# A change to a kernel

A Trainium2 kernel in raw Bass. Each change is traced through the code before it is run; then its result is given, and at the end why.

## The inputs

From the reference program:

~~~python
D_MODEL = 2048
BATCH = 1
SEQ = 256
DEPTH = 1
SGU_WIDTH = D_MODEL // 2
SGU_CHUNK = 128
SGU_GROUPS = 8
SGU_GROUP_DIM = SGU_WIDTH // SGU_GROUPS
HY_WIDTH = D_MODEL // 2
HY_ORDER = 2
HY_SHORT = 3
HY_EMB = 33
HY_BANDS = (HY_EMB - 1) // 2
HY_FILTER_HIDDEN = 64
HY_DIRS = 2
HY_DECAY_TARGET = 1e-2
HY_FAST_DECAY = 0.3
HY_SLOW_DECAY = 1.5
HY_FILTER_INIT_SCALE = 0.05
N_BRANCHES = 2
D_FF = 4 * D_MODEL
IN_WIDTH = 2 * SGU_WIDTH + (HY_ORDER + 1) * HY_WIDTH + N_BRANCHES * D_MODEL
N_MOD = 6
DEEPNORM_ALPHA = (2.0 * DEPTH) ** 0.25
DEEPNORM_BETA = (8.0 * DEPTH) ** -0.25
LN_EPS = 1e-5
DEPTH_2 = 2
PLE_DIM = 256
POOL_EXPAND = 2
E_POOL = POOL_EXPAND * D_MODEL
POOL_WINDOWS = (2, 4, 8, 16)
N_POOL_GROUPS = len(POOL_WINDOWS)
G_POOL = E_POOL // N_POOL_GROUPS
N_HEADS = D_MODEL // 128
Q_RANK = 512
KV_RANK = 512
NOPE_DIM = 128
ROPE_DIM = 64
V_DIM = 128
QK_DIM = NOPE_DIM + ROPE_DIM
E_MLA = N_HEADS * V_DIM
ROPE_THETA = 10000.0
Q_BLOCK = 128
NEG_INF = -1e30
def setup_inputs(seed=0):
    out = dict(first_inputs(seed))
    for name, value in second_inputs(seed + 1).items():
        if name != "x":
            out[name + "_2"] = value
    return out
def setup_inputs(seed=0):
    import zlib
    import numpy as np
    out = dict(_drawn_inputs(seed))
    spreads = {}
    factors = {'b_ada': 4.589,
     'b_in': 8.0,
     'sgu_ln_g': 8.0,
     'sgu_ln_b': 8.0,
     'sgu_b': 8.0,
     'hy_conv_b': 8.0,
     'hy_w1': 5.372,
     'hy_b1': 8.0,
     'hy_w2': 4.528,
     'hy_b2': 8.0,
     'hy_freq': 8.0,
     'hy_w3': 4.513,
     'b_o': 4.278,
     'b_m1': 8.0,
     'b_m2': 3.976,
     'post_norm_2': 2.74,
     'pool_scale_2': 3.306,
     'mla_q_norm_2': 5.577,
     'mla_kv_norm_2': 3.804,
     'ple_norm_2': 23.172}
    for name, (base, spread) in spreads.items():
        noise = np.random.default_rng([zlib.crc32(name.encode()), seed]).standard_normal(out[name].shape)
        drawn = base * np.exp(spread * noise) if base else spread * noise
        out[name] = __import__('jax').numpy.asarray(drawn.astype(out[name].dtype))
    for name, factor in factors.items():
        out[name] = (out[name] * factor).astype(out[name].dtype)
    return out
~~~

## The kernel

This version passes the check below. Parts that the changes do not touch are left out, as marked.

~~~python
from contextlib import ExitStack
import math
import numpy as np
import concourse.bass as bass
from concourse import mybir
from concourse.alu_op_type import AluOpType as ALU
F32 = mybir.dt.float32
F32R = mybir.dt.float32r
I32 = mybir.dt.int32
ACT = mybir.ActivationFunctionType
AX = mybir.AxisListType
ds = bass.ds
P = 128
S = 256
D = 2048
KT = D // P
W1 = D // 2
FF = 4 * D
CH = 512
# ... lines 20 to 26 left out
NOPE, ROPE, VD = 128, 64, 128
# ... lines 28 to 30 left out
HID = 64
# ... lines 32 to 39 left out
def tables():
# ... lines 41 to 44 left out
    tokens = np.concatenate([np.arange(0, S, 2), np.arange(1, S, 2)])
    freqs = np.concatenate([np.arange(P), S - 1 - np.arange(P)])
    forward = [tab[tokens][:, freqs] for tab in (cos_tf, -sin_tf)]
# ... lines 48 to 52 left out
    feats = np.concatenate([lin, np.cos(band * omega), -np.sin(band * omega)], axis=1).T[:, tokens]
    deltas = np.abs(np.linspace(math.log(1e-2) / 1.5, math.log(1e-2) / 0.3, W1))[None, :]
    window = np.exp(-lin * deltas)[tokens]
    pool = np.stack([1.0 / np.minimum(np.arange(16) + 1, width) for width in WINDOWS])
    freq = (10000.0 ** (-np.arange(0, ROPE, 2, dtype=np.float32) / ROPE))[None, :]
    return {
        "k_dft": dft.astype(f32), "k_feats": feats.astype(f32), "k_window": window.astype(f32),
        "k_pool": pool.astype(f32), "k_freq": freq.astype(f32), "k_ident": np.eye(P, dtype=f32),
    }
A2 = [("wwa", "wwa")] * 2
# ... lines 63 to 69 stand in the diff
    ("proj0", 1, [("ww", "")]), ("gate0", 4, [("ww", "ww")]),
    ("mla_in", 1, W2), ("k_pe", 1, [("w", "")]), ("w_uq", 1, [("w", "")] * 6), ("w_ukv", 1, [("w", "")] * 8),
    ("mla_g", 1, [("ww", "ww")] * 4),
    ("w_out", 4, [("ww", "ww")]), ("proj1", 1, [("ww", "")]), ("gate1", 4, [("ww", "ww")]),
# ... lines 74 to 76 left out
class Stage:
    def __init__(self, kinds, parts, first, rounds, chunks):
# ... lines 79 to 84 left out
        self.columns = False
# ... lines 86 to 132 left out
def block_kernel(nc, a, out):
    ctx = ExitStack()
    ST = stages()
    def sem(name):
        return ctx.enter_context(nc.semaphore(name))
    ctx.enter_context(nc.sbuf_tensor("slab", [P, 207 * KB // 4], F32))
    def at(name, kb, shape, dt=F32):
        return nc.alloc_sbuf_tensor_at(name, [P, *shape], dt, offset=16512 + int(kb * KB))
# ... lines 141 to 147 left out
    ya_hi = at("ya_hi", 148, [W1 // P, S], F32R)
    ya_lo = at("ya_lo", 156, [W1 // P, S], F32R)
    acc = [at("ada_acc0", 112, [D]), at("ada_acc1", 120, [D])]
    group_acc = [at(f"group_acc{i}", 112 + 4 * i, [2 * CH]) for i in range(2)]
# ... lines 152 to 162 stand in the diff
    h_dif = at("h_dif", 172, [2, CH])
    h_sum = at("h_sum", 176, [2, CH])
    spec_out = [at(f"spec_out{i}", kb, [4, CH]) for i, kb in enumerate((180, 148, 72, 64))]
    part_u = at("part_u", 164, [2, CH])
    vu = at("vu", 140, [2, 2, W1])
    sgu_g = at("sgu_g", 156, [W1])
    sgu_b = at("sgu_b", 160, [W1])
# ... lines 170 to 243 left out
    ident = at("ident", 202, [P])
# ... lines 245 to 259 left out
    freq = at("freq", 189, [ROPE // 2])
# ... lines 261 to 268 left out
    fm_e = at("fm_e", 203.875, [2, KT])
    lat_ss = at("lat_ss", 206.875, [3, 4])
    sm_max = at("sm_max", 206.75, [4, 2])
# ... lines 272 to 279 stand in the diff
    fm_ps = [ps[:, 4 + 2 * g:6 + 2 * g, :].rearrange("p a (b s) -> p (a b) s", s=S) for g in range(2)]
    xT_ps = [ps[:, 2 * g:2 + 2 * g, :].rearrange("p a (b s) -> p (a b) s", s=S) for g in range(2)]
# ... lines 282 to 288 left out
    ada_added = sem("ada_added")
# ... lines 290 to 299 left out
    hidden_in = sem("hidden_in")
    w3_in = sem("w3_in")
# ... lines 302 to 312 left out
    hid_mm = sem("hid_mm")
    hid_red = sem("hid_red")
# ... lines 315 to 321 stand in the diff
    group_summed = sem("group_summed")
    mod_group = sem("mod_group")
# ... lines 324 to 417 left out
    ADA_COLS = [0, 1, 3, 2, 4, 5]
# ... lines 419 to 466 left out
    def _(sync):
        def load(st, i, j, src):
# ... lines 469 to 473 left out
            if not isinstance(used_a, int) or used_a > 0:
                wait_apart(sync, ada_added, used_a)
            if isinstance(src, tuple):
                n = UNIT // len(src)
                for e, part in enumerate(src):
                    dst = raw[slot][:, e * n:(e + 1) * n].rearrange("p (b n) -> p b n", b=part.shape[1])
                    sync.dma_start(dst, part).then_inc(raw_full[slot], 16)
# ... lines 481 to 484 left out
            dst = raw[slot][:, 0:size]
            if len(src.shape) == 3:
                dst = dst.rearrange("p (k n) -> p k n", k=src.shape[1])
            sync.dma_start(dst, src).then_inc(raw_full[slot], 16)
        def by_chunk(w, q, col, kts=4, width=CH):
            return w.rearrange("(k p) n -> p k n", p=P)[:, kts * q:kts * (q + 1), ds(col, width)]
        w_ada = a["w_ada"][0].rearrange("(k p) n -> p k n", p=P)
        def ada(n, block_n):
            col = ADA_COLS[block_n] * D
# ... lines 494 to 503 left out
        st = ST["first"]
# ... lines 505 to 518 left out
        st = ST["in_vu"]
# ... lines 520 to 542 left out
        st = ST["mix"]
        w = b = 0
        for j, kind in enumerate(st.pattern):
# ... lines 546 to 548 left out
            else:
                src = a["w_branch_a"][0] if w % 4 < 2 else a["w_branch_b"][0]
                load(st, 0, j, by_chunk(src, w % 2, w // 4 * CH))
                w += 1
        st = ST["w_o"]
# ... lines 554 to 592 left out
        st = ST["pool_g"]
        w_group = a["pool_w_group_2"][0].rearrange("g (k p) n -> p g k n", p=P)
        def pool_round(i):
            j = 0
            for c in range(2):
                for q in range(2):
                    src = w_group[:, ds(i, 1), 4 * q:4 * q + 4, c * CH:(c + 1) * CH].rearrange("p g k n -> p (g k) n")
# ... lines 600 to 612 left out
        st = ST["mla_in"]
# ... lines 614 to 640 left out
    def _(pool):
        steps = [0]
        def then(ins):
            steps[0] += 1
            ins.then_inc(g_step, 1)
            pool.wait_ge(g_step, steps[0])
# ... lines 647 to 651 left out
        def start_acc(b):
# ... lines 653 to 655 left out
            col = ADA_COLS[b] * D
            pool.dma_start(buf[0:1, :], a["b_ada"][:, col:col + D]).then_inc(acc_ready[ADA_ACC[b]], 16)
        matrices = [
# ... lines 659 to 669 stand in the diff
        pool.wait_ge(group_summed, 4)
        start_acc(3)
        pool.wait_ge(half_used, end(ST["in_vu"]))
        pool.dma_start(sgu_raw[:], a["sgu_w"][0].rearrange("g q p -> q g p")).then_inc(tables_in, 16)
        pool.dma_start(dft[:, 2:4], a["k_dft"][2:4].rearrange("m (t p) n -> p m t n", p=P)).then_inc(tables_in, 16)
        pool.wait_ge(half_used, chunk_end(ST["in_h"], 0, 0))
# ... lines 676 to 741 left out
    def _(pe):
        mm = nc.tensor.matmul
        def products(st, i, j, half, kt, hi, lo, banks, first, last, tiles=(0, 1)):
            slot = st.half_slot(j, half)
            pe.wait_ge(lo_split, st.half(i, j) + half + 1)
            for c in range(2):
# ... lines 748 to 750 left out
                for t in tiles:
                    bank = banks(c, t)
# ... lines 753 to 766 left out
        def chunk(st, i, c, m, m_static, hi, lo, kts=KT, middle=None):
# ... lines 768 to 779 left out
        def units(st, i, m, hi, lo, which, tiles=(0, 1), c=0, ready=None):
# ... lines 781 to 789 left out
        def split_units(st, i, m, hi, lo, which, c=0, ready=None):
# ... lines 791 to 793 left out
        def turned_chunk(st, m, g, turn_q, hi, lo, ahead=False):
# ... lines 795 to 853 left out
        def turn(g, src, q, slot=None):
# ... lines 855 to 857 left out
            for k in range(4):
                for t in range(2):
                    ins = nc.tensor.transpose(fm_ps[slot][:, k, t * P:(t + 1) * P],
                                              src[:, t, (4 * q + k) * P:(4 * q + k + 1) * P], ident[:])
            ins.then_inc(fm_full, 1)
        def turn_heads(g, q):
            pe.wait_ge(fm_empty, g - 1)
            for k in range(4):
                for t in range(2):
                    ins = nc.tensor.transpose(fm_ps[g % 2][:, k, t * P:(t + 1) * P],
                                              o_tm[:, 4 * q + k, t, :], ident[:])
            ins.then_inc(fm_full, 1)
        def ada_sum(b, bank):
            pe.wait_ge(ada_added, 16 * (b + 1))
            for k in range(KT):
                ins = mm(ps[:, bank, k:k + 1], acc[ADA_ACC[b]][:, k * P:(k + 1) * P], ones[:, 0:1],
                         start=True, stop=True)
            ins.then_inc(ada_summed, 1)
# ... lines 876 to 886 stand in the diff
            nc.tensor.transpose(ps[:, 3, P:2 * P], rows_b[:], ident[:])
            nc.tensor.transpose(ps[:, 3, 3 * P:3 * P + 120], rows_c[0:120, :], ident[0:120, 0:120])
            nc.tensor.transpose(ps[:, 3, 264:328], rows_d[0:64, :], ident[0:64, 0:64])
            pe.wait_ge(pos_ready, 1)
            nc.tensor.transpose(ps[:, 3, 2 * P:2 * P + 2], pos_f[0:2, :], ident[0:2, 0:2]).then_inc(setup_tr, 1)
        def turn_x(q):
# ... lines 893 to 897 left out
            for k in range(4):
                for t in range(2):
                    ins = nc.tensor.transpose(xT_ps[q % 2][:, k, t * P:(t + 1) * P],
                                              res[:, t, (4 * q + k) * P:(4 * q + k + 1) * P], ident[:])
            ins.then_inc(fm_full, 1)
        def filter_product(it, d):
            o, c = it // 2, it % 2
            if it == 1:
                pe.wait_ge(spec_copied, 1 + d)
            elif it > 1:
                pe.wait_ge(spec_copied, 2 * it + d)
# ... lines 909 to 921 stand in the diff
            for f in range(2):
                for t in range(2):
                    ins = mm(ps[:, spec_bank(it, m) + f, :], dft[:, m, t, f * P:(f + 1) * P],
                             (h_sum, h_dif)[m][:, t, :], start=t == 0, stop=t == 1)
            ins.then_inc(spec_mm, 1)
        def group_sum(q):
# ... lines 928 to 933 left out
            pe.wait_ge(ada_added, 8 * (q + 1))
            for n in range(8):
                ins = mm(ps[:, sum_bank(q), n:n + 1], group_acc[q % 2][:, n * P:(n + 1) * P], ones[:, 0:1],
                         start=True, stop=True)
            ins.then_inc(group_summed, 1)
        st = ST["first"]
# ... lines 940 to 943 left out
        def group_unit(q, c, first=None, last=None):
            group_half(q, c, 0, first, False if last is not None else None)
# ... lines 946 to 952 stand in the diff
        pe.wait_ge(matrices_in, 32)
# ... lines 954 to 960 stand in the diff
        turn_x(1)
        spectrum(1, 0)
# ... lines 963 to 995 left out
        st = ST["in_vu"]
# ... lines 997 to 999 left out
        st = ST["in_h"]
# ... lines 1001 to 1016 left out
        st = ST["in_h2"]
# ... lines 1018 to 1035 left out
        def forward(n):
# ... lines 1037 to 1042 left out
            for m in range(2):
                for t in range(2):
                    bank = ps[:, 4 + 2 * m + t, :]
# ... lines 1046 to 1049 left out
        def inverse(n):
            pe.wait_ge(hy_split, 2 * n + 2)
            for ct in range(4):
                part = slice(ct * P, (ct + 1) * P)
                bank = ps[:, 4 + ct // 2, ct % 2 * S:(ct % 2 + 1) * S]
# ... lines 1055 to 1060 left out
        st = ST["in_g"]
# ... lines 1062 to 1070 left out
        st = ST["mix"]
        pe.wait_ge(fm_empty, 6)
        for i in range(4):
# ... lines 1074 to 1076 left out
            if i == 1:
                pe.wait_ge(ada_added, 16 * 4)
# ... lines 1079 to 1087 left out
        st = ST["w_o"]
# ... lines 1089 to 1091 left out
        units(st, 0, 26, x_hi, x_lo, range(2), ready=mixed_turned)
        pe.wait_ge(mix_ready, 4)
        turn(11, mixed[1], 0)
        units(st, 0, 26, x_hi, x_lo, range(2, 4), ready=mixed_turned)
# ... lines 1096 to 1103 left out
        st = ST["m1a"]
# ... lines 1105 to 1120 left out
        st = ST["m2"]
        def m2_chunk(c, which, many=units):
# ... lines 1123 to 1128 left out
        pe.wait_ge(ada_added, 96)
# ... lines 1130 to 1137 left out
        st = ST["pool_u"]
# ... lines 1139 to 1169 left out
        st = ST["pool_out"]
# ... lines 1171 to 1176 left out
        for layer in range(2):
# ... lines 1178 to 1197 left out
        st = ST["mla_in"]
# ... lines 1199 to 1208 left out
        st = ST["k_pe"]
        pe.wait_ge(pair_empty, 87)
        for half in range(2):
            pe.wait_ge(lo_split, st.half(0, 0) + half + 1)
            slot = st.half_slot(0, half)
            for q in range(8):
                wh, wl = (w[slot][:, q * ROPE:(q + 1) * ROPE] for w in (w_hi, w_lo))
                k = 8 * half + q
                bank = ps[0:ROPE, 0, 0:S]
# ... lines 1218 to 1262 left out
        def head_score(h):
# ... lines 1264 to 1268 left out
            for t in range(2):
                keys = slice(0, (t + 1) * P)
                bank = ps[:, 5, t * P:(2 * t + 1) * P]
# ... lines 1272 to 1281 left out
        def head_value(h):
# ... lines 1283 to 1292 left out
            mm(ps[:, 7, P:2 * P], pt[:, 2], v[:, 1], start=False, stop=True).then_inc(o_mm, 1)
# ... lines 1294 to 1311 left out
        st = ST["mla_g"]
# ... lines 1313 to 1327 left out
        st = ST["w_out"]
# ... lines 1329 to 1344 left out
    def _(act):
        steps = [0]
        def then(ins):
            steps[0] += 1
            ins.then_inc(s_step, 1)
            act.wait_ge(s_step, steps[0])
# ... lines 1351 to 1361 left out
        def run_at(st, i, hooks):
            n = 0
            for j, kind in enumerate(st.pattern):
                for half in range(2 if kind == "w" else 0):
                    if n in hooks:
                        hooks[n]()
                    round_half(st, i, j, half)
                    n += 1
            if n in hooks:
                hooks[n]()
        def run(st, i, hook, before=None, tail=None):
# ... lines 1373 to 1388 left out
        def direct(g, hi, scale=None, slot=None):
            act.wait_ge(fm_full, g + 1)
            bank = fm_ps[g % 2 if slot is None else slot]
            if scale is None:
                ins = nc.scalar.copy(hi, bank)
            else:
                for k in range(4):
                    ins = nc.scalar.activation(hi[:, k], bank[:, k], ACT.Copy, scale=scale[:, k:k + 1])
            ins.then_inc(direct_hi, 1)
        def direct_affine(g, q, scale, bias):
# ... lines 1399 to 1401 left out
            for k in range(2):
                n = 4 * q + k
                ins = nc.scalar.activation(y_fm[q % 2][:, k], fm_ps[g % 2][:, k], ACT.Identity, scale=scale[:, n:n + 1],
                                           bias=bias[:, n:n + 1])
# ... lines 1406 to 1409 left out
        def affine(scale, bias, q):
            def read(k, o, i):
                n = 4 * q + k
                if bias is None:
                    return nc.scalar.activation(o, i, ACT.Copy, scale=scale[:, n:n + 1])
                return nc.scalar.activation(o, i, ACT.Identity, scale=scale[:, n:n + 1], bias=bias[:, n:n + 1])
            return read
        def rows(name):
# ... lines 1418 to 1426 stand in the diff
            (rows_b[0:32, :], rows("pool_scale_2")), (rows_b[32:36, :], rows("mla_q_norm_2")),
            (rows_b[36:40, :], rows("mla_kv_norm_2")), (rows_b[40:48, :], a["sgu_b"][0]),
            (rows_b[64:80, :], rows("ln1_g")), (rows_b[80:96, :], rows("ln1_b")),
            (rows_b[100:116, :], a["hy_skip"][0].rearrange("o (k p) -> (o k) p", p=P)),
            (rows_c[0:24, :], rows("b_in")[2 * W1 // P:5 * W1 // P]),
# ... lines 1432 to 1434 left out
            (freq[:], a["k_freq"][0].partition_broadcast(P)),
        ]
        assert len(vectors) == N_VECTORS
# ... lines 1438 to 1446 stand in the diff
        nc.scalar.activation(sig_c[:], ps[:, 4, 0:KT], ACT.Sigmoid).then_inc(c_sig, 1)
        act.wait_ge(rows_zeroed, 1)
        for dst, src in vectors[0:4]:
            act.dma_start(dst, src).then_inc(vectors_in, 16)
# ... lines 1451 to 1458 stand in the diff
            act.wait_ge(fm_full, q + 1)
            nc.scalar.copy(xT[:, 4 * q:4 * q + 4, :], xT_ps[q % 2]).then_inc(fm_empty, 1)
        def spectrum_out(it, m):
            act.wait_ge(spec_mm, 2 * it + m + 1)
            bank = spec_bank(it, m)
            nc.scalar.copy(spec_out[it][:, 2 * m:2 * m + 2], ps[:, bank:bank + 2, :]).then_inc(spec_copied, 1)
        def spectrum_store(it):
            act.wait_ge(spec_copied, 2 * it + 2)
            act.dma_start(spec_dram[it // 2, it % 2], spec_out[it][:].rearrange("p a n -> p (a n)")) \
                .then_inc(spec_stored[it], 16)
        def group_hi(q, half):
# ... lines 1470 to 1472 left out
            for k in (2 * half, 2 * half + 1):
                n = 4 * q + k
                ins = nc.scalar.activation(y_fm[q % 2][:, k], xT[:, n], ACT.Identity, scale=mod[:, 1, n:n + 1],
                                           bias=mod[:, 0, n:n + 1])
            ins.then_inc(h_scaled, 1)
            act.wait_ge(h_scaled, 2 * q + half + 1)
            part = slice(2 * half, 2 * half + 2)
            nc.scalar.copy(x_hi[:, 4 * q + 2 * half:4 * q + 2 * half + 2], y_fm[q % 2][:, part]) \
                .then_inc(fm_hi if half else h_hi, 1)
        st = ST["first"]
# ... lines 1483 to 1520 left out
        def gelu(n):
            act.wait_ge(pair_empty, n + 1)
            part = vu[:, n // 2, :, (n % 2) * CH:(n % 2 + 1) * CH]
            nc.scalar.activation(part, part, ACT.Gelu).then_inc(gelu_done, 1)
# ... lines 1525 to 1528 left out
        def round_dft(m):
            act.wait_ge(fm_lo, 4)
            if m:
# ... lines 1532 to 1538 stand in the diff
        def conv_center(n):
            act.wait_ge(half_used, chunk_end(ST["in_h"], n // 2, n % 2) if n < 4 else chunk_end(ST["in_h2"], 0, n - 4))
            act.wait_ge(pair_empty, 4 + n)
# ... lines 1542 to 1547 left out
            for ct in range(4):
                ins = nc.scalar.activation(z[:, ct], ps[:, 2 * (n % 2) + ct // 2, ct % 2 * S:(ct % 2 + 1) * S],
                                           ACT.Identity, bias=conv_column("z", n, ct))
            ins.then_inc(pair_empty, 1)
            act.wait_ge(pair_empty, 5 + n)
            for ct in range(4):
                ins = nc.scalar.activation(hy[n // 3][:, n % 3, ct], z[:, ct], ACT.Identity,
                                           scale=conv_column("w", n, ct, 1), bias=conv_column("b", n, ct))
            ins.then_inc(z_fm_ready, 1)
# ... lines 1557 to 1565 stand in the diff
                    round_dft(2)
                conv_center(n - 1)
            if n == 1:
                act.wait_ge(var_ready, 1)
                nc.scalar.activation(rstd[:, 0], rstd[:, 0], ACT.Sqrt).then_inc(std_ready, 1)
        st = ST["in_h"]
        for i in range(2):
            run(st, i, sgu_std)
        run(ST["in_h2"], 0, lambda i, c: conv_center(3 + c))
# ... lines 1575 to 1580 left out
        def in_g(i, c):
# ... lines 1582 to 1604 left out
        st = ST["in_g"]
# ... lines 1606 to 1625 left out
        def root_of_var(n):
            act.wait_ge(var_ready, n + 1)
            nc.scalar.activation(rstd[:, 0], mv[:, :, 1], ACT.Sqrt, bias=eps[:, 1:2]).then_inc(std_ready, 1)
        def relu2(n, c):
# ... lines 1630 to 1632 left out
            for k in range(4):
                ins = nc.scalar.activation(ff[:, ds(n * 4 + k, 1)], fm_ps[c][:, k:k + 1], ACT.Relu,
                                           bias=fm_a[:, ds(n * 4 + k, 1)])
# ... lines 1636 to 1704 left out
        def pool_sigmoid(i, c):
# ... lines 1706 to 1711 left out
            for t in range(2):
                ins = nc.scalar.activation(pool_gate[:, t], ps[:, 2 + t, :], ACT.Sigmoid,
                                           scale=rms[:, RMS_X2, 2, t:t + 1])
# ... lines 1715 to 1756 left out
        def gate_sigmoid(layer, c, tiles=(0, 1)):
# ... lines 1758 to 1766 left out
            for t in tiles:
                ins = nc.scalar.activation(gate_sig_tm[c % 2][:, t], pair_bank(m, t), ACT.Sigmoid,
                                           scale=rms[:, RMS_H[layer], 2, t:t + 1])
# ... lines 1770 to 1800 left out
        def rope_sines():
            act.wait_ge(angles, 1)
            for table in (rope_cos, rope_sin):
                nc.scalar.activation(table[:], table[:], ACT.Sin).then_inc(sines, 1)
# ... lines 1805 to 1859 left out
        def head_exp(h):
# ... lines 1861 to 1863 left out
            for t in range(2):
                blocks = slice(t, 2 * t + 1)
                nc.scalar.activation(prob[h % 2][:, blocks], score[h % 2][:, blocks], ACT.Exp,
                                     bias=sm_max[:, h % 4, t:t + 1], accum_out=sm_sum[:, h % 4, t:t + 1]) \
# ... lines 1868 to 1887 left out
        def mla_sigmoid(c):
# ... lines 1889 to 1892 left out
            for t in range(2):
                ins = nc.scalar.activation(mla_sig[c][:, t], pair_bank(m, t), ACT.Sigmoid,
                                           scale=rms[:, RMS_H2, 2, t:t + 1])
# ... lines 1896 to 1916 left out
    def _(dve):
        steps = [0]
        tt, tsc, stt = nc.vector.tensor_tensor, nc.vector.tensor_scalar, nc.vector.scalar_tensor_tensor
        def then(ins):
            steps[0] += 1
            ins.then_inc(v_step, 1)
            dve.wait_ge(v_step, steps[0])
        def rest_unit(st, i, j):
            for half in range(2):
                rest_half(st, i, j, half)
        def rest_half(st, i, j, half):
# ... lines 1928 to 1930 left out
            tt(by_ktile(st, w_lo[slot][:, 0:n]), raw_half(st, j, half),
               by_ktile(st, w_hi[slot][:, 0:n].bitcast(F32)), ALU.subtract).then_inc(lo_split, 1)
        def run_at(st, i, hooks, ada=None):
            n = n_a = 0
            for j, kind in enumerate(st.pattern):
                if kind == "a":
                    block_n, kk = ada(i, n_a)
                    add_ada(st, i, j, block_n, kk)
                    n_a += 1
                for half in range(2 if kind == "w" else 0):
                    if n in hooks:
                        hooks[n]()
                    rest_half(st, i, j, half)
                    n += 1
            if n in hooks:
                hooks[n]()
        def add_ada(st, i, j, block_n, kk):
            dve.wait_ge(raw_full[st.slot(j)], st.landed(i, j))
            done = st.before("a", i, j)
            if isinstance(done, int) and done % 16 == 0:
                dve.wait_ge(acc_ready[ADA_ACC[block_n]], 16 * ADA_NTH[block_n])
            if not isinstance(done, int) or done > 0:
                dve.wait_ge(ada_added, done)
            buf = acc[ADA_ACC[block_n]]
            stt(out=buf[:], in0=raw[st.slot(j)][:], scalar=cond[:, ds(kk, 1)], in1=buf[:], op0=ALU.mult,
                op1=ALU.add).then_inc(ada_added, 1)
        def run(st, i, hook, ada=None, before=None, tail=None):
# ... lines 1958 to 1975 left out
        def direct_rest(g, d, hi, lo, scale=None):
            dve.wait_ge(direct_hi, d + 1)
            bank = fm_ps[g % 2]
# ... lines 1979 to 1991 left out
        def vectors_turned():
# ... lines 1993 to 1998 left out
            tsc(fm_e[:, 1], ps[:, 3, 296 + KT:328], 1.0, None, ALU.add)
            nc.vector.tensor_copy(fm_b[:], ps[:, 3, P:2 * P]).then_inc(vectors_out, 1)
            dve.wait_ge(vectors_out, 1)
        def sine_arg(buf, n, k):
            then(tsc(n, buf, INV_2PI, MAGIC, ALU.mult, ALU.add))
            then(tsc(n, n, MAGIC, None, ALU.subtract))
            for c in TWO_PI:
                then(stt(out=buf, in0=n, scalar=-c, in1=buf, op0=ALU.mult, op1=ALU.add))
            return tsc(buf, buf, SIN_MAX, -SIN_MAX, ALU.min, ALU.max)
# ... lines 2008 to 2018 stand in the diff
                dve.wait_ge(spec_mm, 2 * it + d - 1)
            c, bank = it % 2, spec_bank(it, d)
# ... lines 2021 to 2032 stand in the diff
            then(sine_arg(rope_sin[:], ang_n[:], 0))
            then(tsc(rope_cos[:], rope_sin[:], math.pi / 2, None, ALU.add))
            sine_arg(rope_cos[:], ang_n[:], 0).then_inc(angles, 1)
        def add_first(q, u):
            st, j = ST["first"], group_ada(q, u)
            dve.wait_ge(raw_full[st.slot(j)], st.landed(0, j))
            if u:
                dve.wait_ge(ada_added, 8 * q + u)
            elif q >= 2:
                dve.wait_ge(group_summed, q - 1)
            buf = group_acc[q % 2]
            for e in range(2):
                part = raw[st.slot(j)][:, e * 2 * CH:(e + 1) * 2 * CH]
                gain = cond[:, 2 * u + e:2 * u + e + 1]
                if u + e == 0:
                    ins = tsc(buf[:], part, gain, None, ALU.mult)
                else:
                    ins = stt(out=buf[:], in0=part, scalar=gain, in1=buf[:], op0=ALU.mult, op1=ALU.add)
                if e == 0:
                    then(ins)
            ins.then_inc(ada_added, 1)
        def group_scale(q):
            dve.wait_ge(group_summed, q + 1)
            part = slice(4 * q, 4 * q + 4)
            tt(mod[:, 0:2, part], ps[:, sum_bank(q), 0:8].rearrange("p (b k) -> p b k", b=2), fm_e[:, :, part], ALU.add) \
                .then_inc(mod_group, 1)
        def group_lo(q, half):
            dve.wait_ge(fm_hi if half else h_hi, q + 1)
            part = slice(4 * q + 2 * half, 4 * q + 2 * half + 2)
            tt(x_lo[:, part], y_fm[q % 2][:, 2 * half:2 * half + 2], x_hi[:, part].bitcast(F32), ALU.subtract) \
                .then_inc(fm_lo if half else h_lo, 1)
        def group_rest(q, c):
            rest_unit(ST["first"], 0, group_weights(q, c))
        def group_start(q):
            add_first(q, 0)
            group_scale(q - 1)
            add_first(q, 1)
            group_lo(q - 1, 0)
            group_lo(q - 1, 1)
        add_first(0, 0)
        hidden(0)
# ... lines 2074 to 2092 stand in the diff
        filter_part(2, 0)
        add_first(1, 3)
        group_rest(0, 2)
        add_first(1, 4)
        add_first(1, 5)
        filter_part(2, 1)
        group_rest(1, 0)
        add_first(1, 6)
        add_first(1, 7)
        group_start(2)
        filter_part(3, 0)
        group_rest(1, 1)
        add_first(2, 2)
        add_first(2, 3)
        group_rest(1, 2)
        add_first(2, 4)
        add_first(2, 5)
        filter_part(3, 1)
        group_rest(2, 0)
        add_first(2, 6)
        add_first(2, 7)
# ... lines 2114 to 2129 left out
        def out_of_pair(done, m, out_):
# ... lines 2131 to 2134 left out
            bias = bias_bc[m % 2][:].unsqueeze(1).to_broadcast([P, 2, CH])
            bank = 2 * m if m < 4 else 2 * (m % 2)
            if m == 3:
                dve.wait_ge(part_kept, 1)
                then(tt(part_u[:], part_u[:], bias, ALU.add))
                bias = part_u[:]
            tt(out_, ps[:, bank:bank + 2, :], bias, ALU.add).then_inc(pair_empty, 1)
        def vu_out(m):
            done = first_half(3, m, 1) if m < 3 else end(ST["in_vu"])
            if m == 2:
                dve.wait_ge(spec_stored[1], 16)
            out_of_pair(done, m, vu[:, m // 2, :, (m % 2) * CH:(m % 2 + 1) * CH])
        def conv_sides(n):
            dve.wait_ge(z_fm_ready, n + 1)
            z, to = z_fm[n % 2], hy[n // 3]
            col = n % 3 * (W1 // P) + n // 3 * 4
            for tap in (0, 2):
                for ct in range(4):
                    o, i = to[:, n % 3, ct], z[:, ct]
                    o, i = (o[:, 1:S], i[:, 0:S - 1]) if tap == 0 else (o[:, 0:S - 1], i[:, 1:S])
                    w = CONV["w"] + 24 * tap + col + ct
                    ins = stt(out=o, in0=i, scalar=fm_c[:, w:w + 1], in1=o, op0=ALU.mult, op1=ALU.add)
                if tap == 0:
                    then(ins)
            ins.then_inc(conv_done, 1)
        def gate_out_(n):
            if n >= 2:
                dve.wait_ge(gate_stored[n % 2], 16 * (n // 2))
            out_of_pair(chunk_end(ST["in_g"], n // 2, n % 2), 10 + n, gate_out[n % 2][:])
        def split_dft(m):
            dve.wait_ge(spec_mm, 8)
            dve.wait_ge(dft_round, m // 2 + 1)
# ... lines 2167 to 2174 stand in the diff
            then(ins)
            then(nc.vector.bn_aggr(mv[:, t], stats[:, t, 0:width // CH, :].rearrange("p a b -> p (a b)")))
        def sgu_norm():
            dve.wait_ge(gelu_done, 2)
            for t in range(2):
                moments(vu[:, 0], W1, t)
            tsc(rstd[:, 0], mv[:, :, 1], LN_EPS, None, ALU.add).then_inc(var_ready, 1)
        def sgu_scaled(t):
            if t == 0:
                dve.wait_ge(std_ready, 1)
                then(nc.vector.reciprocal(rstd[:, 1], rstd[:, 0]))
                dve.wait_ge(sgu_consts, 32)
            v = vu[:, 0, t]
# ... lines 2188 to 2194 stand in the diff
            dve.wait_ge(gelu_done, 4)
            for t in range(2):
                dve.wait_ge(sgu_mm, t + 1)
                for g in range(8):
                    u = vu[:, 1, t, g * P:(g + 1) * P]
                    ins = stt(out=u, in0=ps[:, 4 + 2 * t + g // 4, (g % 4) * P:(g % 4 + 1) * P],
                              scalar=fm_b[:, COL["sgu_b"] + g:COL["sgu_b"] + g + 1], in1=u, op0=ALU.add, op1=ALU.mult)
            ins.then_inc(sgu_out, 1)
        def in_h2(i, c):
            conv_sides(3 + c)
            if c == 0:
                sgu_gate()
        run(ST["in_h2"], 0, in_h2, lambda i, n: (2, 12 + n))
        def even_and_odd(n):
# ... lines 2209 to 2211 left out
            tt(hy_re[:, 0], ps[:, 4, :], odd[:, 0], ALU.add)
            then(tt(hy_re[:, 1], ps[:, 4, :], odd[:, 0], ALU.subtract))
            tt(ps[:, 4, :], ps[:, 6, :], odd[:, 1], ALU.add)
            then(tt(ps[:, 5, :], odd[:, 1], ps[:, 6, :], ALU.subtract))
        def multiply_re(n):
# ... lines 2217 to 2221 left out
            tt(prod_re[:], prod_re[:], hy_tmp[:], ALU.subtract).then_inc(hy_prod, 1)
        def multiply_im(n):
# ... lines 2224 to 2228 left out
            tt(k_im, k_im, hy_tmp[:], ALU.add).then_inc(hy_prod, 1)
        def signal_rest(n):
# ... lines 2231 to 2235 left out
            tt(hy_lo[:], ps[:, 6:8, :], hy_hi[:].bitcast(F32), ALU.subtract).then_inc(tm_lo, 1)
        def products_rest(n):
            for m in range(2):
                dve.wait_ge(hy_round, 2 * n + m + 1)
                src = prod_re[:] if m == 0 else spec[:, 2:4]
                tt(prod_lo[m][:], src, prod_hi[m][:].bitcast(F32), ALU.subtract).then_inc(hy_split, 1)
        def regate(n):
# ... lines 2243 to 2248 left out
            for ct in range(4):
                y, col = hy[b][:, 0, ct], COL["skip"] + 8 * o + 4 * b + ct
# ... lines 2251 to 2258 left out
        def yb_rest(b):
            dve.wait_ge(fm_hi, 7 + b)
            tt(hy_r[b][:, 2], hy[b][:, 0], hy_r[b][:, 1].bitcast(F32), ALU.subtract).then_inc(fm_lo, 1)
        def in_g(i, c):
# ... lines 2263 to 2275 left out
        st = ST["in_g"]
# ... lines 2277 to 2281 left out
        st = ST["mix"]
        def mix_out(i, branch):
# ... lines 2284 to 2291 left out
            else:
                tt(mix_b[:], banks, gate_in[n][:, 1], ALU.mult).then_inc(pair_empty, 1)
                dve.wait_ge(pair_empty, 18 + 2 * i + 2)
                tt(mixed[n][:], mixed[n][:], mix_b[:], ALU.add).then_inc(mix_ready, 1)
# ... lines 2296 to 2312 left out
        def branch_add(which, st, c, tiles=(0, 1)):
# ... lines 2314 to 2365 left out
        def affine_rest(q, d):
            for k, done in ((0, normed_half), (2, fm_empty)):
                dve.wait_ge(direct_hi, d + 2 * q + 1 + k // 2)
                part = slice(4 * q + k, 4 * q + k + 2)
                tt(x_lo[:, part], y_fm[q % 2][:, k:k + 2], x_hi[:, part].bitcast(F32), ALU.subtract).then_inc(done, 1)
        def copy_pair(st, i, c, slot, to, free=None):
# ... lines 2372 to 2391 left out
        def first_norm():
# ... lines 2393 to 2398 left out
            tsc(mod[:, 3], ps[:, 0, 0:KT], 1.0, None, ALU.add).then_inc(mod_ready, 1)
# ... lines 2400 to 2402 left out
            tt(mod[:, 5], mod[:, 5], mod[:, 2], ALU.add).then_inc(mod_ready, 1)
# ... lines 2404 to 2421 left out
        def ff_rest(c, u):
            dve.wait_ge(fm_hi, 9 + 16 * c + u)
            s = 4 * (u % 4)
            tt(x_lo[:, s:s + 4], ff[:, 4 * u:4 * u + 4], x_hi[:, s:s + 4].bitcast(F32), ALU.subtract).then_inc(fm_lo, 1)
# ... lines 2426 to 2434 left out
        def ff_prepare(c):
# ... lines 2436 to 2438 left out
            gain, shift, bias = (lnp[c % 2][:, n] for n in range(3))
# ... lines 2440 to 2443 left out
            tt(part, part, wide(shift), ALU.add).then_inc(prep_done, 1)
# ... lines 2445 to 2458 left out
        def pool_levels(n, levels):
# ... lines 2460 to 2462 left out
            for level in levels:
                if level <= top:
                    d, to = 1 << level, (pool_val, pool_sum)[(top - level + 1) % 2]
                    src = pool_src[2 if n == 7 else n % 2][:] if level == 0 else (pool_sum, pool_val)[(top - level + 1) % 2][:]
                    nc.vector.tensor_copy(to[:, :, 0:d], src[:, :, 0:d])
                    then(tt(to[:, :, d:S], src[:, :, d:S], src[:, :, 0:S - d], ALU.add))
        def pool_mean(n):
# ... lines 2470 to 2475 left out
            stt(out=pool_val[:, :, w - 1:S], in0=pool_sum[:, :, w - 1:S], scalar=1.0 / w, in1=u[:, :, w - 1:S],
                op0=ALU.mult, op1=ALU.subtract).then_inc(pooled, 1)
# ... lines 2478 to 2510 left out
        def x2_out(n):
# ... lines 2512 to 2516 left out
            tt(part, part, wide(ln2_b[:, cols(n)]), ALU.add).then_inc(res_ready, 1)
        def sum_squares(k, src):
            nc.vector.reduce_sum(rms[:, k, 0], src, axis=AX.X).then_inc(rms_sum, 1)
# ... lines 2520 to 2613 left out
        def gate_add(layer, c, tiles=(0, 1)):
# ... lines 2615 to 2618 left out
            tt(res[:, part, cols(c)], res[:, part, cols(c)], gated, ALU.add).then_inc(res_ready, 1)
# ... lines 2620 to 2742 left out
        def head_scores(h):
# ... lines 2744 to 2751 left out
            tsc(sm_max[:, h % 4], sm_max[:, h % 4], -1.0, None, ALU.mult).then_inc(score_ready, 1)
# ... lines 2753 to 2812 left out
~~~

## The check

Each version is built for the chip and then run in the instruction-level simulator with its race detector on. The run must end, and the outputs must be finite and agree with the reference within bounds. A version can fail by a data race, a semaphore race, a deadlock, NaN or inf, wrong values, a read of memory that it has not written, or a refusal by the build. The simulator fills memory that was never written with NaN and refuses most reads of bytes that still belong to an earlier tile. The race detector takes semaphore waits and drains, with what follows from them, as order. Queue order serves between TensorE's matmuls and transposes, except in the row-tile case below; on another engine it does not order a compute instruction's write after an earlier compute instruction's read, whatever the distance. It also counts as data races, when nothing orders them, two engines on one PSUM bank and 32-partition quadrant, reads included; two matmuls from different row tiles of one tiling mode into one bank and quadrant; and two Pool instructions in which different Q7 cores both read or both write the same 16 partitions, the cores being counted from each operand's start partition. A wait on an engine's compute instruction covers its earlier compute instructions. Most reads of SBUF or PSUM bytes last written under another tensor's name are refused, padding included.

## Change 1, to the kernel above

~~~diff
--- before.py
+++ after.py
@@ -63,7 +63,7 @@
 W2 = [("ww", "ww")] * 2
 STREAM = [
     ("first", 1, [("aaaaaawaa", "")] + [("aawaawaawaa", "")] * 2 + [("aawaawawaaaw", "www")]),
-    ("in_vu", 1, [("w", "awaaa")]), ("in_h", 2, A2), ("in_h2", 1, A2), ("in_g", 4, [("wwa", "wwaa"), ("ww", "wwa")]),
+    ("in_vu", 1, [("wa", "waaa")]), ("in_h", 2, A2), ("in_h2", 1, A2), ("in_g", 4, [("wwa", "wwaa"), ("ww", "wwa")]),
     ("mix", 1, [("ww", "a")] * 8), ("w_o", 1, [("ww", "wawa")] * 4),
     ("m1a", 4, [("ww", "awwa")] * 2), ("m1b", 4, W2), ("m2", 4, [("ww", "w" * 14)]),
     ("pool_u", 4, W2), ("pool_g", 4, [("ww", ""), ("ww", "ww")] * 2), ("pool_out", 4, [("ww", "wwwwww")]),
@@ -152,11 +152,10 @@
     dft = at("dft", 128, [4, 2, S])
     sgu_wT = at("sgu_wT", 136, [8, P])
     window = at("window", 140, [2, W1])
-    w3 = at("w3", 148, [4 * W1])
-    w3_sum = at("w3_sum", 120, [2 * W1])
+    w3 = at("w3", 156, [2 * W1])
     feats = at("feats", 164, [S])
     w1 = at("w1", 165, [HID])
-    w2 = at("w2", 165.25, [HID])
+    w2 = at("w2", 165.25, [2 * HID])
     hid_arg = at("hid_arg", 166, [S])
     hid_n = at("hid_n", 167, [S])
     sgu_raw = at("sgu_raw", 168, [8, P])
@@ -272,8 +271,8 @@
     sm_sum = at("sm_sum", 206.78125, [4, 2])
     sm_inv = at("sm_inv", 206.8125, [4, 2])
     hid_cols = at("hid_cols", 206.9375, [3])
-    hid_rows = at("hid_rows", 168, [HID])
-    hid_neg = at("hid_neg", 169, [S])
+    hid_rows = at("hid_rows", 168, [2 * HID])
+    hid_dif = at("hid_dif", 169, [S])
     COL = dict(pool_scale=0, q_norm=32, kv_norm=36, sgu_b=40, c=48, ln1_g=64, ln1_b=80, skip=100)
     CONV = dict(z=0, w=24, b=96)
     ps = ctx.enter_context(nc.psum_tensor("ps", [P, 8, CH], F32))
@@ -315,7 +314,7 @@
     hid_sin = sem("hid_sin")
     filt_mm = sem("filt_mm")
     filt_win = sem("filt_win")
-    w3_ready = sem("w3_ready")
+    w3_back_in = sem("w3_back_in")
     c_in = sem("c_in")
     ident_in = sem("ident_in")
     c_turned = sem("c_turned")
@@ -659,11 +658,13 @@
             (window[:], a["k_window"].rearrange("(t p) n -> p t n", p=P)),
             (dft[:, 0:2], a["k_dft"][0:2].rearrange("m (t p) n -> p m t n", p=P)),
         ]
+        pool.wait_ge(hidden_in, 160)
+        pool.dma_start(w3[HID:P, :], a["hy_w3"][0][:, 2 * W1:4 * W1]).then_inc(w3_back_in, 16)
         for dst, src in matrices:
             pool.dma_start(dst, src).then_inc(matrices_in, 16)
-        pool.wait_ge(w3_in, 64)
         x_rows = a["x"][0].rearrange("(t p) n -> p t n", p=P)
         for c in range(4):
+            pool.wait_ge(ada_added, 2 + c)
             pool.dma_start(res[:, :, cols(c)], x_rows[:, :, cols(c)]).then_inc(x_loaded, 16)
         pool.wait_ge(filt_mm, 8)
         start_acc(2)
@@ -876,11 +877,11 @@
         pe.wait_ge(ident_in, 16)
         pe.wait_ge(c_in, 16)
         nc.tensor.transpose(ps[:, 4, 0:KT], c_rows[0:KT, :], ident[0:KT, 0:KT]).then_inc(c_turned, 1)
-        pe.wait_ge(hidden_in, 96)
-        nc.tensor.transpose(ps[0:HID, 1, 0:3], hid_rows[0:3, :], ident[0:3, 0:3])
+        pe.wait_ge(hidden_in, 160)
+        nc.tensor.transpose(ps[:, 1, 0:3], hid_rows[0:3, :], ident[0:3, 0:3])
         mm(ps[0:HID, 0, 0:S], w1[0:EMB, :], feats[0:EMB, :], start=True, stop=True).then_inc(hid_mm, 1)
         pe.wait_ge(hid_sin, 1)
-        mm(ps[0:HID, 0, 0:S], w2[0:HID, :], hid_arg[0:HID, :], start=True, stop=True).then_inc(hid_mm, 1)
+        mm(ps[:, 0, 0:S], w2[0:HID, :], hid_arg[0:HID, :], start=True, stop=True).then_inc(hid_mm, 1)
         def turn_vectors():
             pe.wait_ge(vectors_in, 16 * N_VECTORS)
             nc.tensor.transpose(ps[:, 3, 0:P], rows_a[:], ident[:])
@@ -909,13 +910,7 @@
             for t in range(2):
                 col = o * W1 + c * CH
                 bank, tokens = ps[:, spec_bank(it, d) + t, :], slice(t * P, (t + 1) * P)
-                bwd = w3[0:HID, 2 * W1 + col:2 * W1 + col + CH]
-                if it == 0:
-                    mm(bank, hid_arg[0:HID, tokens], w3[0:HID, 0:CH], start=True, stop=False)
-                    ins = mm(bank, (hid_neg if d else hid_arg)[0:HID, tokens], bwd, start=False, stop=True)
-                else:
-                    part = bwd if d else w3_sum[0:HID, col:col + CH]
-                    ins = mm(bank, hid_arg[0:HID, tokens], part, start=True, stop=True)
+                ins = mm(bank, (hid_dif if d else hid_arg)[:, tokens], w3[:, col:col + CH], start=True, stop=True)
             ins.then_inc(filt_mm, 1)
         def spectrum(it, m):
             pe.wait_ge(filt_win, 2 * it + m + 1)
@@ -946,7 +941,8 @@
             group_half(q, c, 1, False if first is not None else None, last)
         pe.wait_ge(hid_sin, 2)
         pe.wait_ge(cond_ready, 1)
-        pe.wait_ge(w3_in, 64)
+        pe.wait_ge(w3_in, 16)
+        pe.wait_ge(w3_back_in, 16)
         pe.wait_ge(ones_set, 2)
         filter_product(0, 0)
         filter_product(0, 1)
@@ -954,7 +950,6 @@
         spectrum(0, 0)
         turn_vectors()
         spectrum(0, 1)
-        pe.wait_ge(w3_ready, 2)
         filter_product(1, 0)
         filter_product(1, 1)
         turn_x(0)
@@ -1418,9 +1413,8 @@
             return a[name].rearrange("a (k p) -> (a k) p", p=P)
         soon = [
             (feats[0:EMB, :], a["k_feats"], hidden_in), (w1[0:EMB, :], a["hy_w1"][0], hidden_in),
-            (w2[0:HID, :], a["hy_w2"][0], hidden_in), (hid_rows[0:1, :], a["hy_b1"], hidden_in),
-            (hid_rows[1:2, :], a["hy_b2"], hidden_in), (hid_rows[2:3, :], a["hy_freq"], hidden_in),
-        ]
+        ] + [(dst[:, HID * n:HID * (n + 1)], src, hidden_in) for n in range(2) for dst, src in (
+            (w2[0:HID, :], a["hy_w2"][0]), (hid_rows[0:1, :], a["hy_b1"]), (hid_rows[1:2, :], a["hy_b2"]), (hid_rows[2:3, :], a["hy_freq"]))]
         vectors = [
             (rows_a[0:64, :], rows("b_m1")), (rows_a[64:96, :], rows("pre_norm_2")),
             (rows_a[96:128, :], rows("ple_norm_2")), (pos_i[0:2, :], rows("positions_2")),
@@ -1438,9 +1432,7 @@
         act.dma_start(ident[:], a["k_ident"]).then_inc(ident_in, 16)
         for dst, src, done in soon:
             act.dma_start(dst, src).then_inc(done, 16)
-        for part in range(4):
-            columns = slice(part * W1, (part + 1) * W1)
-            act.dma_start(w3[0:HID, columns], a["hy_w3"][0][:, columns]).then_inc(w3_in, 16)
+        act.dma_start(w3[0:HID, :], a["hy_w3"][0][:, 0:2 * W1]).then_inc(w3_in, 16)
         act.wait_ge(ones_set, 1)
         nc.scalar.activation(warm[:], ones[:], ACT.Sigmoid)
         act.wait_ge(c_turned, 1)
@@ -1451,8 +1443,10 @@
         for layer in range(2):
             act.wait_ge(hid_red, layer + 1)
             if layer:
-                nc.scalar.activation(hid_neg[0:HID, :], hid_arg[0:HID, :], ACT.Sin, scale=-1.0)
-            nc.scalar.activation(hid_arg[0:HID, :], hid_arg[0:HID, :], ACT.Sin).then_inc(hid_sin, 1)
+                nc.scalar.activation(hid_dif[0:HID, :], hid_arg[0:HID, :], ACT.Sin)
+                nc.scalar.activation(hid_dif[HID:P, :], hid_arg[HID:P, :], ACT.Sin, scale=-1.0)
+            part = slice(0, P if layer else HID)
+            nc.scalar.activation(hid_arg[part, :], hid_arg[part, :], ACT.Sin).then_inc(hid_sin, 1)
         for dst, src in vectors[4:]:
             act.dma_start(dst, src).then_inc(vectors_in, 16)
         def x_turned(q):
@@ -1532,7 +1526,7 @@
                 act.wait_ge(tables_in, 32)
             part = slice(0, S if m else P)
             nc.scalar.copy(dft_hi[:, m:m + 2, :, part], dft[:, m:m + 2, :, part]).then_inc(dft_round, 1)
-        run_at(ST["in_vu"], 0, {2: lambda: gelu(0), 4: lambda: (gelu(1), round_dft(0), gelu(2))})
+        run_at(ST["in_vu"], 0, {2: lambda: gelu(0), 4: lambda: gelu(1)})
         def conv_column(name, n, ct, tap=0):
             col = CONV[name] + 24 * tap + n % 3 * (W1 // P) + n // 3 * 4 + ct
             return fm_c[:, col:col + 1]
@@ -1557,9 +1551,11 @@
         def sgu_std(i, c):
             n = 2 * i + c
             if n == 0:
+                gelu(2)
                 gelu(3)
                 spectrum_store(2)
                 spectrum_store(3)
+                round_dft(0)
             else:
                 if n == 2:
                     sgu_wT_copy()
@@ -2008,11 +2004,11 @@
         def hidden(layer):
             dve.wait_ge(hid_mm, layer + 1)
             if layer == 0:
-                then(nc.vector.tensor_copy(hid_cols[0:HID, :], ps[0:HID, 1, 0:3]))
-            bias = hid_cols[0:HID, layer:layer + 1]
-            freq = hid_cols[0:HID, 2:3]
-            then(tsc(hid_arg[0:HID, :], ps[0:HID, 0, 0:S], bias, freq, ALU.add, ALU.mult))
-            sine_arg(hid_arg[0:HID, :], hid_n[0:HID, :], layer).then_inc(hid_red, 1)
+                then(nc.vector.tensor_copy(hid_cols[:], ps[:, 1, 0:3]))
+            part = slice(0, P if layer else HID)
+            bias, freq = hid_cols[part, layer:layer + 1], hid_cols[part, 2:3]
+            then(tsc(hid_arg[part, :], ps[part, 0, 0:S], bias, freq, ALU.add, ALU.mult))
+            sine_arg(hid_arg[part, :], hid_n[part, :], layer).then_inc(hid_red, 1)
         def filter_part(it, d):
             dve.wait_ge(filt_mm, 2 * it + d + 1)
             if it:
@@ -2021,12 +2017,6 @@
             if it + d == 0:
                 dve.wait_ge(matrices_in, 32)
             tt((h_sum, h_dif)[d][:], ps[:, bank:bank + 2, :], window[:, :, c * CH:(c + 1) * CH], ALU.mult).then_inc(filt_win, 1)
-        def filter_weights():
-            dve.wait_ge(w3_in, 64)
-            fwd, bwd = w3[0:HID, CH:2 * W1], w3[0:HID, 2 * W1 + CH:4 * W1]
-            tt(w3_sum[0:HID, CH:], fwd, bwd, ALU.add).then_inc(w3_ready, 1)
-            dve.wait_ge(w3_ready, 1)
-            tt(bwd, fwd, bwd, ALU.subtract).then_inc(w3_ready, 1)
         def rope_angles():
             for t in range(2):
                 then(tsc(rope_sin[:, t], freq[:], pos[:, t:t + 1], None, ALU.mult))
@@ -2074,19 +2064,18 @@
         add_first(0, 1)
         hidden(1)
         add_first(0, 2)
+        filter_part(0, 0)
         add_first(0, 3)
-        filter_part(0, 0)
-        filter_weights()
+        filter_part(0, 1)
+        add_first(0, 4)
         positions()
-        add_first(0, 4)
-        filter_part(0, 1)
         add_first(0, 5)
         group_rest(0, 0)
         vectors_turned()
+        filter_part(1, 0)
         add_first(0, 6)
-        filter_part(1, 0)
+        filter_part(1, 1)
         add_first(0, 7)
-        filter_part(1, 1)
         group_start(1)
         group_rest(0, 1)
         add_first(1, 2)
@@ -2167,8 +2156,15 @@
             part = slice(0, S if m else P)
             tt(dft_lo[:, m:m + 2, :, part], dft[:, m:m + 2, :, part], dft_hi[:, m:m + 2, :, part].bitcast(F32),
                ALU.subtract).then_inc(dft_split, 1)
-        run_at(ST["in_vu"], 0, {0: lambda: vu_out(0), 2: lambda: vu_out(1), 4: lambda: (split_dft(0), vu_out(2))},
-               lambda i, n: (2, n))
+        st = ST["in_vu"]
+        vu_out(0)
+        rest_unit(st, 0, 0)
+        add_ada(st, 0, 1, 2, 0)
+        vu_out(1)
+        rest_unit(st, 0, 2)
+        vu_out(2)
+        for n in range(1, 4):
+            add_ada(st, 0, 2 + n, 2, n)
         def moments(src, width, t):
             for n in range(width // CH):
                 ins = nc.vector.bn_stats(stats[:, t, n, :], src[:, t, n * CH:(n + 1) * CH])
@@ -2188,7 +2184,7 @@
             then(tsc(v, v, mv[:, t, 0:1], rstd[:, 1, t:t + 1], ALU.subtract, ALU.mult))
             then(tt(v, v, sgu_g[:], ALU.mult))
             tt(v, v, sgu_b[:], ALU.add).then_inc(vn_ready, 1)
-        run_at(ST["in_h"], 0, {4: lambda: vu_out(3), 8: sgu_norm, 12: lambda: conv_sides(0)}, lambda i, n: (2, 4 + n))
+        run_at(ST["in_h"], 0, {4: lambda: vu_out(3), 6: lambda: split_dft(0), 8: sgu_norm, 12: lambda: conv_sides(0)}, lambda i, n: (2, 4 + n))
         run_at(ST["in_h"], 1, {0: lambda: sgu_scaled(0), 4: lambda: conv_sides(1), 6: lambda: split_dft(2), 8: lambda: sgu_scaled(1),
                                12: lambda: conv_sides(2)}, lambda i, n: (2, 8 + n))
         def sgu_gate():
~~~

### Trace

1. Hunks in order.
- `STREAM`: `in_vu` parts go from `("w","awaaa")` to `("wa","waaa")`.
- Buffers: `w3` is 2048 floats at 156 and `w3_sum` is gone. `w2` and `hid_rows` become 128 floats wide; `hid_neg` becomes `hid_dif`.
- `w3_ready` is replaced by `w3_back_in`.
- Pool: waits `hidden_in` 160, loads `w3[HID:P]`, and paces the `res` loads by `ada_added` 2 to 5.
- PE: the second hidden product covers 128 rows, each filter product is one matmul per token tile, and the `w3_ready` wait is removed.
- ACT: 10 `soon` loads, one `w3` load, Sin on two halves, `gelu(2)` and `round_dft(0)` moved into `sgu_std`.
- DVE: `hidden` widened, `filter_weights` removed, filter parts moved earlier, `in_vu` written out by hand, `split_dft(0)` moved to `in_h` hook 6.

2. Space. `w3` takes 8192 bytes, KiB 156 to 164, inside the old 148 to 164. `w2` is 512 bytes, 165.25 to 165.75, below `hid_arg` at 166. `hid_rows` is 512 bytes, 168 to 168.5, below `hid_dif` at 169 to 170, which `sgu_raw` (168 to 172) later covers. Its DMA sits behind `pool.wait_ge(half_used, end(ST["in_vu"]))`, reached by PE only after the `hid_dif` products in its queue. The overlap is ordered.

3. Load counts. `soon` holds 2 + 2×4 = 10 loads, 160 in all, so `hidden_in` 160 is the full total and no partial count is used. `w3_in` and `w3_back_in` each have one DMA, and both are waited at 16. The two loads fill partitions 0:64 and 64:128 with columns 0:2048 and 2048:4096 of a 64-row source. All of `w3` is written before the first product.

4. Hidden layers. The transpose of `hid_rows[0:3,:]` (3×128) gives `ps[:,1,0:3]`, filled in both halves, so `hid_cols[:]` reads only written rows. Layer 0 still uses 64 rows. In layer 1, `w2[0:HID,:]` is 64×128 and `hid_arg[0:HID,:]` is 64×256, giving 128×256 fp32, 1 KiB in bank 0, with `start=True`. DVE then writes `hid_arg` and `hid_n` on all 128 rows before reading the upper ones. Does this overwrite `hid_arg` under the matmul reading it? `dve.wait_ge(hid_mm, layer + 1)` closes it. The starts are partitions 0 and 64, and each operand pair agrees.

5. Sin in place. ACT reads `hid_arg` halves into `hid_dif`, then `nc.scalar.activation(hid_arg[part, :], hid_arg[part, :], ACT.Sin)` overwrites them with no wait. Is this a write after read? Queue order alone is not accepted for it by the stated rule. The removed `hid_neg` line had this very relation over rows 0:64 in a version that passes; the final instruction itself reads every byte it writes. The new lines add the same relation over rows 64:128 and one more instruction of distance. On values, ACT is strict FIFO per the Trainium skill, so the earlier reads stream ahead. This stays a residual doubt, without new kind of hazard. `hid_sin` 2 on the last instruction covers the two `hid_dif` writes for PE.

6. Filter values. Upper rows of `hid_arg` repeat the lower; those of `hid_dif` are negated. For d=0, K=128 sums s·fwd + s·bwd; for d=1, s·fwd − s·bwd. Columns `o*W1 + c*CH` run 0, 512, 1024, 1536 in both row halves. This equals the old `it == 0` pair and the old `w3_sum` and difference for later trips.

7. Removed waits. PE's `w3_ready` 2 guarded only `w3_sum` and the overwritten `bwd`; neither is produced now. Bank reuse for it=1 keeps `spec_copied` 1+d, and it>1 keeps 2·it+d. `h_sum` and `h_dif` reuse keeps the `spec_mm` wait. Pool's `w3_in` wait named no reader of `res`.

8. Pool pacing, cycle check. `ada_added` 2 to 5 needs `add_first(0,1)` to `add_first(0,4)`. DVE before the last of these needs `filt_mm` 1 and 2 and `matrices_in` 32. Pool issues `w3` back and `matrices` before the paced loads, and PE reaches both products without `x`. No cycle appears. The wait inside `turn_x` is left out.

9. First-stage DVE order. `filter_part(1,0)` now precedes `add_first(0,6)`. It needs `filt_mm` 3, hence `turn_vectors` (`pos_ready`, from `positions`, earlier), `spectrum(0,1)` (`filt_win` 2, earlier) and `spec_copied` 1 on ACT. `filter_part(1,1)` needs `spec_copied` 2. Must ACT consume a raw unit behind add 6 first? Weight unit (0,0) precedes add 6 in `"aaaaaawa"`; the next weight unit follows two more adds of group 1, which already came after both filter parts. ACT's exact order is left out.

10. `in_vu`. Both spellings, if joined, give w a w a a a. By hand: unit 0, add j=1, unit 2, adds j=3, 4, 5 with kk 1 to 3. These match the old loop, and `vu_out` 0, 1, 2 keep the `pair_empty` order. `vu_out(2)` now precedes three adds; it waits on `first` halves and `spec_stored[1]`. Where the first part's length matters to `Stage` is left out.

11. The moved DFT rounding. ACT's `sgu_std(0,0)` does `gelu(2)`, `gelu(3)`, then `round_dft(0)`. DVE gives `vu_out(3)` at hook 4 and takes `split_dft(0)` at hook 6. Does DVE block ACT? If ACT's hook comes after 4 halves, the latest DVE count it needs is `pair_empty` 4, reached at DVE hook 4. If it comes after 8, ACT must round halves 6 and 7 while DVE has finished 0 to 5; two half slots would already suffice. Hook placement is left out, and both readings drain. `sgu_norm` needs `gelu_done` 2, already given; `sgu_gate` needs 4, and the order 0, 1, 2, 3 holds. `split_dft(0)` still precedes `split_dft(2)`, so `dft_round` 1 then 2 match.

12. Weighing. No printed line gives a certain failure. The riskiest new access is PE's read of all 128 rows of `hid_dif` and `w3`, closed by `pe.wait_ge(hid_sin, 2)`, `pe.wait_ge(w3_in, 16)` and `pe.wait_ge(w3_back_in, 16)`. The remaining doubts are the in-place Sin and a hidden stage cycle. The forecast is a pass.

Verdict before the run: it passes the check (chance of passing: 79 in 100).

### Result

The version failed with a data race.

~~~text
RaceCondition: Single-core race (core 0)
WRITE(hid_arg_78) without proper synchronization with prior op READ(hid_arg_78) which is Activation instruction #20, but this WRITE is only synchronized with Activation instructions through #19.
Prior Instruction I-15317 : ACT Activation wait:S[hid_red]>=2 out=[dt.float32@hid_dif_224_set:[[256, 64], [1, 256]]] in=[dt.float32@hid_arg_78_set:[[256, 64], [1, 256]], 0, 1, 0] func=ActivationFunctionType.Sin 
Current Instruction I-15319 : ACT Activation out=[dt.float32@hid_arg_78_set:[[256, 128], [1, 256]]] in=[dt.float32@hid_arg_78_set:[[256, 128], [1, 256]], 0, 1, 0] func=ActivationFunctionType.Sin  update:S[hid_sin]++1
~~~

## Trying a fix

Step 5 raised this hazard, then excused it. Current I-15319 writes 128 rows of `hid_arg`; prior I-15317, Activation #20, reads 64, and order reaches only #19. The upper-half Sin has the same relation. One completed `then` on it covers both reads; waiting after each would only repeat it.

~~~diff
--- before.py
+++ after.py
@@ -1445,5 +1445,5 @@
             if layer:
                 nc.scalar.activation(hid_dif[0:HID, :], hid_arg[0:HID, :], ACT.Sin)
-                nc.scalar.activation(hid_dif[HID:P, :], hid_arg[HID:P, :], ACT.Sin, scale=-1.0)
+                then(nc.scalar.activation(hid_dif[HID:P, :], hid_arg[HID:P, :], ACT.Sin, scale=-1.0))
             part = slice(0, P if layer else HID)
             nc.scalar.activation(hid_arg[part, :], hid_arg[part, :], ACT.Sin).then_inc(hid_sin, 1)
~~~

The wait on `s_step` covers the upper read and the earlier lower one, so the in-place Sin is ordered after both. `then` advances its own count, so later waits shift with it, and `hid_sin` still ends at 2. No space changes and the wait needs no other engine. The main risk is a fault behind this one, in the left-out stage code or the moved DFT rounding; a pass is likelier. Chance of passing: 82 in 100.

The patched version passed the check.

The run confirms that one completed wait ahead of the last Sin satisfies the detector for both halves; the patched version was not run on a chip. The patch cures the fault and gives up the overlap of the upper-half Sin with the in-place one. The printed `then` shifts its own later waits; that no other wait on `s_step` uses a fixed count rests on left-out lines. The moved `round_dft(0)` and the hand-written `in_vu` passed only together with the rest.

## Why change 1 failed

The deciding rule comes from the check: on an engine other than TensorE, queue order does not order a compute instruction's write after an earlier compute instruction's read, whatever the distance. Before the change no printed wait protected these lines either; the read and the in-place write then covered the same 64 rows.

On the chip this is unclear: the Trainium skill gives ScalarE a strict FIFO queue but also overlapping back-to-back ACTIVATEs.

The trace in hindsight. Step 5 stated the rule that condemns the lines, then let them go because "The removed `hid_neg` line had this very relation over rows 0:64 in a version that passes". The appeal to strict FIFO answered a question about values, while the rule counts neither queue order nor distance. Applying it to the new lines, with no `act.wait_ge` between read and write, would have given the data race before the run.

The earlier version's pass was weak evidence, since the change made the write wider than either read. Why the checker let the old pair pass is not shown.

Step 12's "No printed line gives a certain failure" falls with step 5. Step 9 misquoted the pattern: `"aaaaaawaa"` has eight adds, not seven; its order argument survives. Step 3's count of 160 stands.

To carry over. When a compute instruction on an engine other than TensorE reads a buffer that a later compute instruction on the same engine overwrites, look for a semaphore wait or a drain that orders the two, directly or through what follows from it, under this checker; neither FIFO order nor a similar unguarded pair in a passing version closes the question.
